# A change to a kernel

A Trainium2 kernel in raw Bass. Each change is traced through the code before it is run; then its result is given, and at the end why.

## The inputs

From the reference program:

~~~python
D_MODEL = 1024
BATCH = 1
SEQ = 1024
DEPTH = 2
DEC_BATCH = 1
DEC_SEQ = 32
PAST_LEN = 512
CHUNK = 64
N_META = 16
Q_BLOCK = 128
N_A = DEPTH // 2
N_B = DEPTH - N_A
A_HEADS = 8
A_HEAD_DIM = 128
A_WIDTH = A_HEADS * A_HEAD_DIM
A_IN = 4 * A_WIDTH + A_HEADS
FORGET_BIAS_INIT = 3.0
B_HEADS = 8
QK_NOPE = 128
QK_ROPE = 64
V_HEAD = 128
KV_LORA = 256
Q_LORA = 384
B_WIDTH = B_HEADS * V_HEAD
B_IN = Q_LORA + B_WIDTH
MLA_SCALE = (QK_NOPE + QK_ROPE) ** -0.5
ROPE_BASE = 10000.0
EPS = 1e-6
NEG = -1e30
kernel_name = 'yoco_fox_mla_streaming_encoder'
_drawn_inputs = setup_inputs
def setup_inputs(seed: int = 0) -> dict:
    key = jax.random.key(seed)
    ks = jax.random.split(key, 22)
    def nrm(k, shape, scale=1.0):
        return scale * jax.random.normal(k, shape, jnp.float32)
    return {
        'x_prompt': nrm(ks[0], (BATCH, SEQ, D_MODEL)),
        'x_sample': nrm(ks[1], (DEC_BATCH, DEC_SEQ, D_MODEL)),
        'cache_fox_k': nrm(ks[2], (N_A, DEC_BATCH, PAST_LEN, A_HEADS, A_HEAD_DIM)),
        'cache_fox_v': nrm(ks[3], (N_A, DEC_BATCH, PAST_LEN, A_HEADS, A_HEAD_DIM)),
        'cache_fox_logf': jax.nn.log_sigmoid(FORGET_BIAS_INIT + nrm(ks[4], (N_A, DEC_BATCH, PAST_LEN, A_HEADS))),
        'cache_mla_ckv': nrm(ks[5], (DEC_BATCH, PAST_LEN, KV_LORA)),
        'cache_mla_krope': nrm(ks[6], (DEC_BATCH, PAST_LEN, QK_ROPE)),
        'meta': nrm(ks[7], (N_META, D_MODEL)),
        'a_norm': 1.0 + nrm(ks[8], (N_A, D_MODEL), 0.02),
        'a_w_in': nrm(ks[9], (N_A, D_MODEL, A_IN), D_MODEL ** -0.5),
        'a_b_forget': FORGET_BIAS_INIT + nrm(ks[10], (N_A, A_HEADS), 0.5),
        'a_w_out': nrm(ks[11], (N_A, A_WIDTH, D_MODEL), A_WIDTH ** -0.5),
        'kv_norm': 1.0 + nrm(ks[12], (D_MODEL,), 0.02),
        'w_dkv': nrm(ks[13], (D_MODEL, KV_LORA + QK_ROPE), D_MODEL ** -0.5),
        'kv_lat_norm': 1.0 + nrm(ks[14], (KV_LORA,), 0.02),
        'w_ukv': nrm(ks[15], (KV_LORA, B_HEADS * (QK_NOPE + V_HEAD)), KV_LORA ** -0.5),
        'b_norm': 1.0 + nrm(ks[16], (N_B, D_MODEL), 0.02),
        'b_w_in': nrm(ks[17], (N_B, D_MODEL, B_IN), D_MODEL ** -0.5),
        'b_q_norm': 1.0 + nrm(ks[18], (N_B, Q_LORA), 0.02),
        'b_w_uq': nrm(ks[19], (N_B, Q_LORA, B_HEADS * (QK_NOPE + QK_ROPE)), Q_LORA ** -0.5),
        'b_w_out': nrm(ks[20], (N_B, B_WIDTH, D_MODEL), B_WIDTH ** -0.5),
        'final_norm': 1.0 + nrm(ks[21], (D_MODEL,), 0.02),
    }
def setup_inputs(seed=0):
    import zlib
    import numpy as np
    out = dict(_drawn_inputs(seed))
    spreads = {}
    factors = {'cache_fox_logf': 3.225,
     'a_norm': 2.97,
     'kv_norm': 2.875,
     'kv_lat_norm': 2.928,
     'b_norm': 8.0,
     'b_q_norm': 8.0,
     'final_norm': 2.748}
    for name, (base, spread) in spreads.items():
        noise = np.random.default_rng([zlib.crc32(name.encode()), seed]).standard_normal(out[name].shape)
        drawn = base * np.exp(spread * noise) if base else spread * noise
        out[name] = __import__('jax').numpy.asarray(drawn.astype(out[name].dtype))
    for name, factor in factors.items():
        out[name] = (out[name] * factor).astype(out[name].dtype)
    return out
~~~

## The kernel

This version passes the check below. Parts that the changes do not touch are left out, as marked.

~~~python
from contextlib import ExitStack
import numpy as np
import concourse.bass as bass
from concourse import mybir
F32 = mybir.dt.float32
F32R = mybir.dt.float32r
BF16 = mybir.dt.bfloat16
ALU = mybir.AluOpType
ACT = mybir.ActivationFunctionType
AX_X = mybir.AxisListType.X
P = 128
D = 1024
KT = D // P
HEADS = 8
DH = 128
N_SAMPLE, N_META, SEQ, PAST = 32, 16, 1024, 512
L = N_META + SEQ
SMALL = N_SAMPLE + N_META
T = SMALL + SEQ
NT = 1 + SEQ // P
# ... lines 21 to 29 left out
CHUNK_W = 358
CHUNKS = [(0, CHUNK_W), (CHUNK_W, CHUNK_W), (2 * CHUNK_W, T - 2 * CHUNK_W)]
GROUPS = [(range(0, 4), 0, SMALL + 3 * P), (range(4, 8), SMALL + 3 * P, 4 * P), (range(8, 9), SMALL + 7 * P, P)]
S9W = (PAST + SMALL) // 2
def tile_cols(t):
    return (0, SMALL) if t == 0 else (SMALL + P * (t - 1), P)
def score_pieces(i):
    end = SMALL + P * (i + 1)
    used = end - N_SAMPLE
    if i == 0:
        return N_SAMPLE, 1, 256, used
    if i < 3:
        return N_SAMPLE, 1, used, used
    if i < 7:
        return N_SAMPLE, 2, used // 2, used
    return end - 3 * 348, 3, 348, 3 * 348
def prob_groups(i):
    blocks = list(range(i + 2))
    return [blocks[n:n + 4] for n in range(0, len(blocks), 4)]
TURNS = [("K", g) for g in range(3)] + [("C", 0), ("S", 0)] + [
    (i, g) for i in range(8) for g in range(len(prob_groups(i)))]
TURNS_PER_BANK = [(len(TURNS) + 1) // 2, len(TURNS) // 2]
# ... lines 52 to 92 stand in the diff
        return n % 2, TURNS_PER_BANK[n % 2] * h + n // 2
    @staticmethod
    def split(use, h):
        return len(SPLIT_TURNS) * h + SPLIT_TURNS.index(use)
# ... lines 97 to 101 left out
        last = pe.matmul(out, ll, rh, start=False, stop=stop and k == n - 1)
    return last
def wait_apart(eng, sem, value, waited):
    eng.wait_ge(sem, value)
    eng.sem_inc(waited, 1)
# ... lines 107 to 112 left out
def attention(nc, m, fox, dram):
    pre = "fox_" if fox else "mla_"
    turns = Turns(fox)
    NKV = NT if fox else NT + NC
    bank = m.bank
    S, PT, O, PJ = bank[0:3], bank[3:5], bank[5], bank[6:8]
    ident = m.ident
    with ExitStack() as st:
# ... lines 121 to 128 left out
        key_hi, key_lo = sb("key_hi", [P, T], F32R), sb("key_lo", [P, T], F32R)
        key_32 = sb("key_32", [P, P])
        query_hi, query_lo = sb("query_hi", [P, T], F32R), sb("query_lo", [P, T], F32R)
        value_hi, value_lo = sb("value_hi", [P, NT, DH], F32R), sb("value_lo", [P, NT, DH], F32R)
        gate = sb("gate", [P, T])
        gate_tanh = sb("gate_tanh", [P, CHUNK_W])
        probs = sb("probs", [P, T])
        probs_s = sb("probs_s", [SMALL, PAST + SMALL])
        pT_hi, pT_lo = sb("pT_hi", [P, NT, 2 * P], F32R), sb("pT_lo", [P, NT, 2 * P], F32R)
# ... lines 138 to 141 left out
        kv_nat, query_32 = m.kv_nat, m.query_32
# ... lines 143 to 153 left out
        proj_full, proj_free = [sem("proj_full0"), sem("proj_full1")], [sem("proj_free0"), sem("proj_free1")]
        turn_full, turn_free = [sem("turn_full0"), sem("turn_full1")], [sem("turn_free0"), sem("turn_free1")]
        turn_rounded = sem("turn_rounded")
        scores_full, max_done, exp_done, probs_ready = sem("scores_full"), sem("max_done"), sem("exp_done"), sem("probs_ready")
        out_full, out_ready, out_stored = sem("out_full"), sem("out_ready"), [sem("out_stored0"), sem("out_stored1")]
        gate_tanhed, gate_ready = sem("gate_tanhed"), sem("gate_ready")
        query_rounded, value_rounded = sem("query_rounded"), sem("value_rounded")
        query_split, value_split = sem("query_split"), sem("value_split")
# ... lines 162 to 166 left out
        pe_waited, dve_waited, pool_waited = sem("pe_waited"), sem("dve_waited"), sem("pool_waited")
# ... lines 168 to 173 left out
        def heads(eng, body):
            with eng.Fori(0, HEADS - 1) as h:
                body(h, False)
            body(HEADS - 1, True)
        FIRST = 1
        started = turn_free + proj_free + out_stored + [exp_done, max_done, out_ready, gate_ready, qg_w_split, out_full]
        @block.tensor
# ... lines 181 to 194 stand in the diff
                    pe.wait_ge(cache_loaded, 32 * h + 32)
                pe.wait_ge(turn_free[b], FIRST + nth)
                for t in range(NC):
                    src = cache_k[:, t, :] if fox else kv_nat[:, NT + t, 0:DH]
                    last = pe.transpose(PT[b][:, P * t:P * t + P], src, ident[:, :])
                last.then_inc(turn_full[b], 1)
            def gate_chunk(h, c):
                b, nth = turns.proj(("gate", c), h)
                col, w = CHUNKS[c]
                if c == 0:
                    pe.wait_ge(qg_w_split, FIRST + h)
                pe.wait_ge(proj_free[b], FIRST + nth)
                three_pass(pe, PJ[b][:, 0:w],
                           [(g_w_hi[:, k, GCOL:GCOL + DH], g_w_lo[:, k, GCOL:GCOL + DH],
                             m.act_hi[:, k, col:col + w], m.act_lo[:, k, col:col + w]) for k in range(KT)]
                           ).then_inc(proj_full[b], 1)
            def small_scores(h):
                pe.wait_ge(exp_done if not fox else max_done, FIRST + NT * h)
                b, nth = turns.turn(("C", 0), h)
                pe.wait_ge(turn_free[b], FIRST + nth + 1)
                pe.wait_ge(query_split, h + 1)
                if not fox:
                    pe.wait_ge(rope_loaded, 16 * h + 16)
                q = query_32[:, 0:SMALL]
                pieces = [(0, 0, S9W, cache_keyT, 0), (1, 0, PAST - S9W, cache_keyT, S9W), (1, PAST - S9W, P, key_32, 0)]
                for b, c, n, keys, kc in pieces:
                    last = pe.matmul(S[b][0:SMALL, c:c + n], q, keys[:, kc:kc + n], start=True, stop=fox)
                    if not fox:
                        hidden = N_SAMPLE if keys is key_32 else n
                        half = hidden // 2
                        for e in (c, c + half):
                            pe.matmul(S[b][0:SMALL, e:e + half], m.mask_meta[0:1, :], m.mask_big[0:1, 0:half], start=False, stop=False)
                        if keys is key_32:
                            pe.matmul(S[b][0:SMALL, c + N_SAMPLE:c + SMALL], m.mask_sample[0:1, :], m.mask_big[0:1, 0:N_META],
                                      start=False, stop=False)
                        rc = kc if keys is key_32 else P + kc
                        last = pe.matmul(S[b][0:SMALL, c:c + n], rope_qs[:, :],
                                         m.rope_k32[0:ROPE, rc:rc + n], start=False, stop=True)
                last.then_inc(scores_full, 1)
            def scores(h, i):
# ... lines 235 to 241 stand in the diff
                    first_bank = 0
                    pe.wait_ge(exp_done if not fox else max_done, FIRST + NT * h + i + 1)
                qc, _ = tile_cols(i + 1)
                for p in range(pieces):
                    out = S[first_bank + p][:, 0:w]
                    k0 = first + p * w
                    last = three_pass(pe, out, [(query_hi[:, qc:qc + P], query_lo[:, qc:qc + P],
                                                 key_hi[:, k0:k0 + w], key_lo[:, k0:k0 + w])], stop=fox)
                    if fox:
                        continue
                    if i == 7 and p == 0:
                        pe.matmul(out[:, 0:4], m.mask_all[0:1, :], m.mask_big[0:1, 0:4], start=False, stop=False)
                    if p == pieces - 1:
                        e = first + used - k0 - 64
                        pe.matmul(out[:, e:e + 64], m.mask_first[0:1, :], m.mask_big[0:1, 0:64], start=False, stop=False)
                    pe.matmul(out, rope_q[:, qc:qc + P], m.rope_k_hi[:, k0:k0 + w], start=False, stop=False)
                    last = pe.matmul(out, rope_q[0:ROPE, qc:qc + P], m.rope_k_lo[0:ROPE, k0:k0 + w], start=False, stop=True)
                last.then_inc(scores_full, 1)
            def turn_small(h):
                b, nth = turns.turn(("S", 0), h)
                pe.wait_ge(probs_ready, NT * h + 1)
                wait_apart(pe, turn_free[b], FIRST + nth, pe_waited)
                for k in range(NC + 1):
                    n = P if k < NC else SMALL
# ... lines 266 to 286 stand in the diff
                    pe.matmul(O[:, 0:P], v, pT_s[:, k, :], start=k == 0, stop=False)
                pe.matmul(O[:, 0:P], value_small[0:SMALL, :], pT_s[0:SMALL, NC, :], start=False, stop=True).then_inc(out_full, 1)
            def values(h, j):
                for g in range(len(prob_groups(2 * j + 1))):
                    b, nth = turns.turn((2 * j + 1, g), h)
                    pe.wait_ge(turn_free[b], FIRST + nth + 1)
                pe.wait_ge(zeroed, h + 1)
                pe.wait_ge(out_ready, FIRST + 5 * h + 1 + j)
                terms = []
                for k in range(2 * j + 3):
                    n = tile_cols(k)[1]
                    terms.append((value_hi[0:n, k, :], value_lo[0:n, k, :], pT_hi[0:n, k, :], pT_lo[0:n, k, :]))
                three_pass(pe, O[:, 0:2 * P], terms).then_inc(out_full, 1)
            def next_kv(h, t):
                b, nth = turns.proj(("next_kv", t), h)
                if t == 0:
                    pe.wait_ge(kv_w_split, h + 1)
                pe.wait_ge(proj_free[b], FIRST + nth)
# ... lines 305 to 312 left out
            def next_q(h, c):
                b, nth = turns.proj(("next_q", c), h)
                col, w = CHUNKS[c]
                if c == 0:
                    pe.wait_ge(qg_w_split, FIRST + h + 1)
                pe.wait_ge(proj_free[b], FIRST + nth)
                three_pass(pe, PJ[b][:, 0:w],
                           [(g_w_hi[:, k, 0:DH], g_w_lo[:, k, 0:DH], m.act_hi[:, k, col:col + w], m.act_lo[:, k, col:col + w])
                            for k in range(KT)]).then_inc(proj_full[b], 1)
# ... lines 322 to 328 stand in the diff
                        gate_chunk(h, n)
                    elif step == "small_scores":
                        small_scores(h)
                    elif step == "scores":
                        scores(h, n)
# ... lines 334 to 340 stand in the diff
                        values(h, n)
                    elif step == "next_kv":
                        next_kv(h, n)
# ... lines 344 to 368 stand in the diff
                act.wait_ge(turn_full[b], nth + 1)
# ... lines 370 to 383 stand in the diff
                                   bias=neg_max[0:SMALL, 0:1], accum_out=row_sum[0:SMALL, 0:1]).then_inc(exp_done, 1)
                else:
# ... lines 386 to 392 stand in the diff
                if fox:
                    act.activation(probs[:, first:first + used], decay[i % 2][:, first:first + used], ACT.Exp, scale=-1.0,
                                   bias=bias, accum_out=total).then_inc(exp_done, 1)
                else:
                    w = min(w, used)
                    act.activation(probs[:, first:first + used].rearrange("p (a b) -> p a b", a=pieces),
                                   m.score_banks(2 if i == 0 else 0, pieces)[:, :, 0:w], ACT.Exp,
                                   bias=bias, accum_out=total).then_inc(exp_done, 1)
            def turn_small(h):
                b, nth = turns.turn(("S", 0), h)
# ... lines 403 to 416 stand in the diff
                    act.wait_ge(value_split, h + 1)
                    if fox:
# ... lines 419 to 422 left out
                n = P if t >= NT else tile_cols(t)[1]
                if fox:
                    act.activation(kv_nat[0:n, t, :], PJ[b][0:n, 0:2 * DH], ACT.Copy, scale=m.rms_rows[0:n, t:t + 1]).then_inc(proj_free[b], 1)
                else:
                    act.activation(kv_nat[0:n, t, :], PJ[b][0:n, 0:2 * DH], ACT.Copy).then_inc(proj_free[b], 1)
# ... lines 428 to 451 stand in the diff
            steps_done = [0]
            def chain(ins, h):
# ... lines 454 to 472 stand in the diff
                b, nth = turns.proj(("gate", c), h)
                col, w = CHUNKS[c]
                dve.wait_ge(proj_full[b], nth + 1)
                dve.tensor_tensor(gate[:, col:col + w], PJ[b][:, 0:w], m.rms_cols[:, col:col + w], ALU.mult).then_inc(proj_free[b], 1)
            def gate_mul(h, c):
                col, w = CHUNKS[c]
# ... lines 479 to 489 stand in the diff
                    wait_apart(dve, decay_ready, NT * h + 1, dve_waited)
                    halves = lambda x: x.rearrange("p (a b) -> p a b", a=2)
                    dve.tensor_tensor_reduce(halves(decay_s[:, :]), src, halves(decay_s[:, :]), 1.0, FMAX,
# ... lines 493 to 500 stand in the diff
                src = m.score_banks(2 if i == 0 else 0, pieces)[:, :, 0:w]
                if fox:
                    wait_apart(dve, decay_ready, NT * h + i + 2, dve_waited)
                    cut = lambda x: x[:, first:first + used].rearrange("p (a b) -> p a b", a=pieces)
                    dve.tensor_tensor_reduce(cut(decay[i % 2]), src, cut(decay[i % 2]), 1.0, FMAX,
# ... lines 506 to 521 stand in the diff
                dve.scalar_tensor_tensor(out=out_buf[:, n % 2, 0:w], in0=O[:, 0:w], scalar=0.5, in1=gate[:, col:col + w],
                                         op0=ALU.mult, op1=ALU.mult).then_inc(out_ready, 1)
            def next_q(h, c):
                b, nth = turns.proj(("next_q", c), h)
                col, w = CHUNKS[c]
                dve.wait_ge(proj_full[b], nth + 1)
                dve.scalar_tensor_tensor(out=query_32[:, col:col + w], in0=PJ[b][:, 0:w], scalar=-FOX_SCALE,
                                         in1=m.rms_cols[:, col:col + w], op0=ALU.mult, op1=ALU.mult).then_inc(proj_free[b], 1)
            def head(h, last):
# ... lines 531 to 557 stand in the diff
        def _(pool):
            pool.memset(pT_hi[:, :, :].bitcast(F32), 0.0)
            pool.memset(pT_lo[:, :, :].bitcast(F32), 0.0)
# ... lines 561 to 564 left out
            pool.memset(probs[:, 0:N_SAMPLE], 0.0).then_inc(pool_step, 1)
# ... lines 566 to 573 left out
            def zero_upper(h):
                wait_apart(pool, out_full, FIRST + 5 * h, pool_waited)
                pool.memset(pT_hi[:, 2:7:2, 0:P].bitcast(F32), 0.0)
                pool.memset(pT_lo[:, 2:7:2, 0:P].bitcast(F32), 0.0).then_inc(zeroed, 1)
            def split_weights(h, stage, hi, lo, done):
                chain(pool.tensor_scalar(hi, stage, 1.0, 0.0, ALU.mult, ALU.add), h)
                pool.tensor_tensor(lo, stage, hi.bitcast(F32), ALU.subtract).then_inc(done, 1)
# ... lines 581 to 640 left out
        def _(sp):
            def store_out(h, n, col, w):
                sp.wait_ge(out_ready, FIRST + 5 * h + n + 1)
                sp.dma_start((dram.gated if fox else dram.gated_b)[bass.ds(h * DH, DH), col:col + w], out_buf[:, n % 2, 0:w]).then_inc(out_stored[n % 2], 16)
# ... lines 645 to 660 left out
            def head(h, last):
# ... lines 662 to 669 left out
                if not last:
                    if fox:
                        load_cache(h + 1)
                    else:
                        sp.wait_ge(value_split, h + 1)
# ... lines 675 to 692 left out
            sp.wait_ge(out_stored[0], FIRST + 16 * 3 * HEADS)
            sp.wait_ge(out_stored[1], FIRST + 16 * 2 * HEADS)
            if fox:
                sp.wait_ge(kv_stored, 96 * HEADS)
def embed(nc, m, dram):
    bank = m.bank
    ident = m.ident
    with ExitStack() as st:
# ... lines 701 to 733 left out
        proj_full, proj_free = [sem("proj_full0"), sem("proj_full1")], [sem("proj_free0"), sem("proj_free1")]
# ... lines 735 to 738 left out
        def _(sp):
            for t in range(NT):
                if t == 0:
                    sp.dma_start(x_nat[0:N_SAMPLE, 0, :], dram.x_sample).then_inc(x_loaded[0], 16)
                    sp.dma_start(x_nat[N_SAMPLE:SMALL, 0, :], dram.meta).then_inc(x_loaded[0], 16)
                    sp.dma_start(ident[:, :], dram.ident).then_inc(const_loaded, 16)
# ... lines 745 to 747 left out
                if t == 3:
                    sp.dma_start(wf[:, :, :], dram.a_w_in[:, 3 * D:3 * D + HEADS].rearrange("(k p) n -> p k n", p=P)).then_inc(f_in_loaded, 16)
# ... lines 750 to 753 left out
            for n, (g, k) in enumerate(parts):
                sp.wait_ge(xt_ready, n + 1)
                _, col, width = GROUPS[g]
                sp.dma_start(dram.resid[P * k:P * k + P, col:col + width], xt[:, n % 3, 0:width]).then_inc(xt_stored[n % 3], 16)
# ... lines 758 to 771 left out
        def _(pool):
# ... lines 773 to 780 left out
            pool.tensor_tensor(wf_lo[:, :, :], wf[:, :, :], wf_hi[:, :, :].bitcast(F32), ALU.subtract).then_inc(wf_split, 1)
            for n, (loaded, hi, lo) in enumerate(((kv_w_loaded, m.kv_w_hi, m.kv_w_lo), (q_w_loaded, m.g_w_hi, m.g_w_lo))):
# ... lines 783 to 785 left out
                pool.tensor_tensor(lo[:, :, :], m.stage[:, :, :], hi[:, :, :].bitcast(F32), ALU.subtract).then_inc(w_split, 1)
        @block.tensor
        def _(pe):
            pe.wait_ge(const_loaded, 32)
            for n, (g, k) in enumerate(parts):
                tiles, col, width = GROUPS[g]
# ... lines 792 to 816 left out
            for t in range(NT):
                c, w = tile_cols(t)
                if t >= 2:
                    pe.wait_ge(proj_free[t % 2], t // 2)
# ... lines 821 to 824 left out
            for c, (col, w) in enumerate(CHUNKS):
                b, nth = (1, 4) if c == 0 else (0, 5) if c == 1 else (1, 5)
                pe.wait_ge(proj_free[b], nth)
# ... lines 828 to 837 left out
        def _(act):
# ... lines 839 to 848 left out
            for n, (g, k) in enumerate(parts):
                tiles, col, width = GROUPS[g]
# ... lines 851 to 860 left out
            for g, (tiles, col, width) in enumerate(GROUPS):
                act.wait_ge(rms_full, g + 1)
                act.activation(m.rms_cols[:, col:col + width], bank[3 + g][:, 0:width], ACT.Copy).then_inc(rms_ready, 1)
            for t in range(NT):
# ... lines 865 to 872 left out
                act.activation(m.kv_nat[0:w, t, :], bank[6 + t % 2][0:w, 0:2 * DH], ACT.Copy,
                               scale=m.rms_rows[0:w, t:t + 1]).then_inc(proj_free[t % 2], 1)
        @block.vector
        def _(dve):
            def part_low(n):
                g, k = parts[n]
                tiles, col, width = GROUPS[g]
# ... lines 880 to 882 left out
                dve.tensor_copy(xt[:, n % 3, 0:width], bank[n % 4][:, 0:width]).then_inc(xt_ready, 1)
                dve.scalar_tensor_tensor(out=m.act_lo[:, k, col:col + width], in0=bank[n % 4][:, 0:width], scalar=a_gain[:, k:k + 1],
                                         in1=m.act_hi[:, k, col:col + width].bitcast(F32), op0=ALU.mult,
                                         op1=ALU.subtract).then_inc(part_free, 1)
            def newton_small():
# ... lines 888 to 895 left out
                for t in range(NT):
                    dve.tensor_scalar(diag[:, t, :], ident[:, :], m.rms_rows[:, t:t + 1], None, ALU.mult).then_inc(diag_ready, 1)
# ... lines 898 to 910 left out
            dve.tensor_copy(log_f[:, T:T + PAST], bank[0][0:HEADS, :]).then_inc(f_step, 1)
# ... lines 912 to 918 left out
            dve.scalar_tensor_tensor(out=f_exp[:, :], in0=f_abs[:, :], scalar=-1.0, in1=f_exp[:, :], op0=ALU.add,
                                     op1=ALU.subtract).then_inc(f_step, 1)
            dve.wait_ge(f_step, 7)
            dve.tensor_tensor(f_exp[:, :], f_exp[:, :], log_f[:, 0:T], ALU.subtract).then_inc(f_step, 1)
# ... lines 923 to 931 left out
            for c, (col, w) in enumerate(CHUNKS):
                b, nth = (1, 4) if c == 0 else (0, 5) if c == 1 else (1, 5)
                dve.wait_ge(proj_full[b], nth + 1)
                dve.scalar_tensor_tensor(out=m.query_32[:, col:col + w], in0=bank[6 + b][:, 0:w], scalar=-FOX_SCALE,
                                         in1=m.rms_cols[:, col:col + w], op0=ALU.mult, op1=ALU.mult).then_inc(proj_free[b], 1)
            dve.wait_ge(f_nat_full, 2)
            dve.tensor_copy(log_f_nat[0:SMALL, 0, :], bank[1][0:SMALL, 0:HEADS])
            dve.tensor_copy(log_f_nat[:, 1:NT, :], bank[1][:, HEADS:NT * HEADS].rearrange("p (t h) -> p t h", h=HEADS)).then_inc(f_step, 1)
# ... lines 940 to 955 left out
        self.ident, self.rotate, self.cos, self.sin, self.masks = a["ident"], a["rotate"], a["cos"], a["sin"], a["masks"]
# ... lines 957 to 966 left out
        self.gated = scratch("gated", [D, T])
# ... lines 968 to 979 left out
def out_projection(nc, m, dram, name, gated_src, w_out, resid_src, resid_dst, final):
    bank = m.bank
    with ExitStack() as st:
# ... lines 983 to 1012 left out
        def _(sp):
# ... lines 1014 to 1051 left out
        def _(pool):
# ... lines 1053 to 1055 left out
            def split(i, q):
                n = 2 * i + q
                wait_apart(pool, w_loaded[q], 16 * i + 16, pool_waited)
                wait_apart(pool, y_full, 6 * i, pool_waited)
                pool.tensor_scalar(w_hi[q][:, :, :], w_in[:, q, :, :], 1.0, 0.0, ALU.mult, ALU.add).then_inc(w_rounded, 1)
                pool.wait_ge(w_rounded, n + 1)
                pool.tensor_tensor(w_lo[q][:, :, :], w_in[:, q, :, :], w_hi[q][:, :, :].bitcast(F32), ALU.subtract).then_inc(w_split, 1)
# ... lines 1063 to 1070 left out
            with pool.Fori(0, PAIRS - 1) as i:
                for q in range(2):
# ... lines 1073 to 1079 left out
                    pool.tensor_tensor(w_lo[q][:, :, :], w_in[:, q, :, :], w_hi[q][:, :, :].bitcast(F32), ALU.subtract).then_inc(w_split, 1)
# ... lines 1081 to 1084 left out
        def _(pe):
# ... lines 1086 to 1115 left out
        def _(act):
            for h in range(HEADS):
                act.wait_ge(o_loaded[h % 2], 16 * (h // 2) + 16)
                act.activation(o_hi[:, h, :], o_in[:, h % 2, :], ACT.Copy).then_inc(o_rounded, 1)
# ... lines 1120 to 1138 left out
        def _(dve):
# ... lines 1140 to 1162 left out
    for c, (col, w) in enumerate(CHUNKS):
        dve.wait_ge(full, c + 1)
        last = dve.tensor_scalar(var[:, col:col + w], banks[c][:, 0:w], 1.0 / n_features, EPS, ALU.mult, ALU.add)
# ... lines 1166 to 1173 left out
def latents(nc, m, dram):
    bank = m.bank
    ident = m.ident
    with ExitStack() as st:
# ... lines 1178 to 1215 left out
        def _(sp):
# ... lines 1217 to 1244 left out
        def _(pool):
# ... lines 1246 to 1275 left out
        def _(pe):
# ... lines 1277 to 1327 left out
        def _(act):
# ... lines 1329 to 1368 left out
        def _(dve):
            count = [0]
# ... lines 1371 to 1436 left out
def queries(nc, m, dram):
    bank = m.bank
    with ExitStack() as st:
# ... lines 1440 to 1473 left out
        def _(sp):
# ... lines 1475 to 1502 left out
        def _(pool):
            count = [0]
# ... lines 1505 to 1508 left out
            def split(n):
                q = n % 2
                pool.wait_ge(w_loaded[q], 16 * KQ * (n // 2) + 16 * KQ)
                if n >= 2:
                    pool.wait_ge(full, USES * (n - 1))
                parts = []
                for k in range(KQ):
                    for c0, c1, s0, s1 in ((0, 2 * DH, 0, DH), (2 * DH, PW, DH, QK_HEAD)):
                        cut = lambda x: x[q][:, k, c0:c1].rearrange("p (a n) -> p a n", a=2)
                        parts.append((stage[q][:, k, :, s0:s1], cut(w_hi), cut(w_lo)))
                for s, hi, lo in parts:
                    last = pool.tensor_scalar(hi, s, 1.0, 0.0, ALU.mult, ALU.add)
                chain(last)
                for s, hi, lo in parts:
                    last = pool.tensor_tensor(lo, s, hi.bitcast(F32), ALU.subtract)
                last.then_inc(w_split, 1)
# ... lines 1525 to 1559 left out
        def _(pe):
# ... lines 1561 to 1589 left out
        def _(act):
# ... lines 1591 to 1605 left out
        def _(dve):
# ... lines 1607 to 1640 left out
def final_norm(nc, m, dram):
    ident = m.ident
    with ExitStack() as st:
# ... lines 1644 to 1655 left out
        gain_loaded, turned, squared, mean, root, step = sem("gain_loaded"), sem("turned"), sem("squared"), sem("mean"), sem("root"), sem("step")
# ... lines 1657 to 1659 left out
        def banks(t, n):
            return m.psum[0:n, 2 * (t % RING):2 * (t % RING) + 2, :]
        def rows(x, n):
            return x.rearrange("p (a b) -> p a b", a=2)
        @block.sync
        def _(sp):
# ... lines 1666 to 1675 left out
        def _(pe):
# ... lines 1677 to 1684 left out
        def _(act):
# ... lines 1686 to 1703 left out
        def _(dve):
# ... lines 1705 to 1734 left out
        m.bank = [m.psum[:, b, :] for b in range(8)]
        m.score_banks = lambda first, n: m.psum[:, first:first + n, :]
        m.ident = m.sbuf(whole, "ident", [P, P])
# ... lines 1738 to 1831 left out
~~~

## The check

Each version is built for the chip and then run in the instruction-level simulator with its race detector on. The run must end, and the outputs must be finite and agree with the reference within bounds. A version can fail by a data race, a semaphore race, a deadlock, NaN or inf, wrong values, a read of memory that it has not written, or a refusal by the build. The simulator fills memory that was never written with NaN and refuses most reads of bytes that still belong to an earlier tile.

## Change 1, to the kernel above

~~~diff
--- before.py
+++ after.py
@@ -52,41 +52,55 @@
 SPLIT_TURNS = [u for u in TURNS if u[0] not in ("C", "S")]
 def head_steps(fox, last):
     if fox:
-        fill = {1: ["g1"], 2: ["g2", "m1"], 3: ["m2", "k0"], 4: ["k1", "k2"], 5: ["k3", "k4"],
-                6: ["k5", "k6"], 7: ["k7", "k8"], 8: ["q0", "q1", "q2"]}
+        fill = {"start": "g1", 0: "k0", 1: "g2", 2: "k1", 3: "k2", 4: "k3 k4", 5: "k5", 6: "k6 k7", "end": "k8 q0", "after": "q1 q2"}
     else:
-        fill = {1: ["g1"], 2: ["g2", "m1", "k0"], 3: ["m2", "k1", "k2"], 4: ["k3", "k4"], 5: ["k5", "k6"],
-                6: ["k7", "k8"], 7: ["k9", "k10"], 8: ["k11", "k12"]}
-    def filled(i):
-        return [("gate", int(f[1:])) if f[0] == "g" else ("gate_mul", int(f[1:])) if f[0] == "m" else
-                ("next_kv", int(f[1:])) if f[0] == "k" else ("next_q", int(f[1:]))
-                for f in fill[i] if not (last and f[0] in "kq")]
-    steps = [("turn_keys", 0), ("turn_cache", 0), ("gate", 0), ("small_scores", 0), ("scores", 0), ("gate_mul", 0)]
-    steps += [("turn_small", 0), ("turn_probs", 0), ("scores", 1), ("small_values", 0)]
-    for i in range(1, 8):
-        steps += filled(i) + [("turn_probs", i)]
+        fill = {"start": "g1", 0: "", 1: "k0", 2: "g2", 3: "k1", 4: "k2 k3 k4 k5", 5: "k6 k7", 6: "k8 k9 k10", "end": "k11 k12", "after": ""}
+    kinds = {"g": "gate", "k": "next_kv", "q": "next_q"}
+    def filled(slot):
+        return [(kinds[f[0]], int(f[1:])) for f in fill[slot].split() if not (last and f[0] in "kq")]
+    def gate_done(c):
+        return [("gate_tanh", c), ("gate_mul", c)]
+    steps = [("turn_keys", 0), ("turn_keys", 1), ("gate", 0), ("split_query", 0), ("turn_keys", 2), ("turn_cache", 0),
+             ("small_scores", 0), ("scores", 0), ("small_max", 0), ("max", 0), ("small_exp", 0), ("exp", 0),
+             ("small_rescale", 0), ("rescale", 0)]
+    steps += gate_done(0) + [("split_values", 0)] + filled("start") + [("turn_small", 0)]
+    for i in range(8):
+        groups = len(prob_groups(i))
+        steps += [("turn_probs", (i, g)) for g in range(min(groups, 2))]
         if i < 7:
-            steps += [("scores", i + 1)]
-        if i % 2 and i < 7:
+            steps += [("scores", i + 1), ("max", i + 1)]
+        if i == 1:
+            steps += gate_done(1) + [("gated", 0)]
+        if i in (2, 4, 6):
+            steps += [("gated", i // 2)]
+        if i == 4:
+            steps += gate_done(2)
+        steps += [("turn_probs", (i, g)) for g in range(2, groups)]
+        if i < 7:
+            steps += [("exp", i + 1), ("rescale", i + 1)]
+        if i == 0:
+            steps += [("small_values", 0)]
+        steps += filled(i if i < 7 else "end")
+        if i % 2:
             steps += [("values", i // 2)]
-    return steps + filled(8) + [("values", 3)]
+    return steps + filled("after") + [("gated", 4)]
 class Turns:
     def __init__(self, fox):
-        self.steps = head_steps(fox, False)
-        proj = [s for s in self.steps if s[0] in ("gate", "next_kv", "next_q")]
-        self.proj_bank, self.proj_nth, seen = {}, {}, [0, 0]
-        for n, s in enumerate(proj):
-            b = n % 2
-            self.proj_bank[s], self.proj_nth[s] = b, seen[b]
-            seen[b] += 1
-        self.proj_per_head = seen
+        self.tables = {}
+        for last in (False, True):
+            banks, seen = {}, [0, 0]
+            for n, s in enumerate(s for s in head_steps(fox, last) if s[0] in ("gate", "next_kv", "next_q")):
+                banks[s] = (n % 2, seen[n % 2])
+                seen[n % 2] += 1
+            self.tables[last] = banks
+            if not last:
+                self.proj_per_head = seen
     def proj(self, step, h):
-        b = self.proj_bank[step]
-        return b, self.proj_per_head[b] * h + self.proj_nth[step]
-    def after_next(self, h):
-        kv = [s for s in self.proj_bank if s[0] != "gate"]
-        return [(b, 1 + max(self.proj(s, 0)[1] for s in kv if self.proj_bank[s] == b) + self.proj_per_head[b] * h)
-                for b in range(2)]
+        b, nth = self.tables[isinstance(h, int) and h == HEADS - 1][step]
+        return b, self.proj_per_head[b] * h + nth
+    def after_next_kv(self, h):
+        return [(b, 1 + max(nth for s, (bank, nth) in self.tables[False].items() if s[0] == "next_kv" and bank == b)
+                 + self.proj_per_head[b] * h) for b in range(2)]
     @staticmethod
     def turn(use, h):
         n = TURNS.index(use)
@@ -181,14 +195,14 @@
         def _(pe):
             for first in started:
                 pe.sem_inc(first, FIRST)
-            def turn_keys(h):
-                for g, (tiles, col, width) in enumerate(GROUPS):
-                    b, nth = turns.turn(("K", g), h)
-                    wait_apart(pe, turn_free[b], FIRST + nth, pe_waited)
-                    for t in tiles:
-                        c, n = tile_cols(t)
-                        last = pe.transpose(PT[b][:, c - col:c - col + n], kv_nat[0:n, t, 0:DH], ident[0:n, 0:n])
-                    last.then_inc(turn_full[b], 1)
+            def turn_keys(h, g):
+                tiles, col, width = GROUPS[g]
+                b, nth = turns.turn(("K", g), h)
+                wait_apart(pe, turn_free[b], FIRST + nth, pe_waited)
+                for t in tiles:
+                    c, n = tile_cols(t)
+                    last = pe.transpose(PT[b][:, c - col:c - col + n], kv_nat[0:n, t, 0:DH], ident[0:n, 0:n])
+                last.then_inc(turn_full[b], 1)
             def turn_cache(h):
                 b, nth = turns.turn(("C", 0), h)
                 if fox:
@@ -235,7 +249,10 @@
                 first, pieces, w, used = score_pieces(i)
                 if i == 0:
                     first_bank = 2
-                    pe.wait_ge(value_split, h + 1)
+                    pe.wait_ge(query_split, h + 1)
+                    for g in range(3):
+                        b, nth = turns.turn(("K", g), h)
+                        pe.wait_ge(turn_free[b], FIRST + nth + 1)
                     if not fox:
                         pe.wait_ge(rope_split_loaded, 16 * h + 16)
                 else:
@@ -266,21 +283,21 @@
                     last = pe.transpose(PT[b][0:n, SMALL * k:SMALL * k + SMALL], probs_s[:, P * k:P * k + n],
                                         ident[0:SMALL, 0:SMALL])
                 last.then_inc(turn_full[b], 1)
-            def turn_probs(h, i):
-                for g, blocks in enumerate(prob_groups(i)):
-                    b, nth = turns.turn((i, g), h)
-                    if g == 0:
-                        pe.wait_ge(probs_ready, NT * h + i + 2)
-                        wait_apart(pe, turn_free[b], FIRST + nth, pe_waited)
-                    else:
-                        pe.wait_ge(turn_free[b], FIRST + nth)
-                    for s, k in enumerate(blocks):
-                        c, n = tile_cols(k)
-                        last = pe.transpose(PT[b][0:n, P * s:P * s + P], probs[:, c:c + n], ident[:, :])
-                    last.then_inc(turn_full[b], 1)
+            def turn_probs(h, i, g):
+                b, nth = turns.turn((i, g), h)
+                if g == 0:
+                    pe.wait_ge(probs_ready, NT * h + i + 2)
+                    wait_apart(pe, turn_free[b], FIRST + nth, pe_waited)
+                else:
+                    pe.wait_ge(turn_free[b], FIRST + nth)
+                for s, k in enumerate(prob_groups(i)[g]):
+                    c, n = tile_cols(k)
+                    last = pe.transpose(PT[b][0:n, P * s:P * s + P], probs[:, c:c + n], ident[:, :])
+                last.then_inc(turn_full[b], 1)
             def small_values(h):
                 b, nth = turns.turn(("S", 0), h)
                 pe.wait_ge(turn_free[b], FIRST + nth + 1)
+                pe.wait_ge(value_split, h + 1)
                 pe.wait_ge(out_ready, FIRST + 5 * h)
                 for k in range(NC):
                     v = cache_v[:, k, :] if fox else kv_nat[:, NT + k, DH:2 * DH]
@@ -322,7 +339,7 @@
             def head(h, last):
                 for step, n in head_steps(fox, last):
                     if step == "turn_keys":
-                        turn_keys(h)
+                        turn_keys(h, n)
                     elif step == "turn_cache":
                         turn_cache(h)
                     elif step == "gate":
@@ -334,7 +351,7 @@
                     elif step == "turn_small":
                         turn_small(h)
                     elif step == "turn_probs":
-                        turn_probs(h, n)
+                        turn_probs(h, *n)
                     elif step == "small_values":
                         small_values(h)
                     elif step == "values":
@@ -344,25 +361,30 @@
                     elif step == "next_q":
                         next_q(h, n)
                 if not last:
-                    for b, count in turns.after_next(h):
+                    for b, count in turns.after_next_kv(h):
                         pe.wait_ge(proj_free[b], FIRST + count)
             heads(pe, head)
         @block.scalar
         def _(act):
-            def turn_keys(h):
-                if fox:
+            def turn_keys(h, g):
+                if g == 0:
+                    for b in range(2):
+                        act.wait_ge(proj_free[b], FIRST + turns.proj_per_head[b] * h)
+                if fox and g == 0:
                     for dst_p, dst_s, col in ((dram.new_k_prompt, dram.new_k_sample, 0), (dram.new_v_prompt, dram.new_v_sample, DH)):
                         act.dma_start(dst_s[:, bass.ds(h * DH, DH)], kv_nat[0:N_SAMPLE, 0, col:col + DH]).then_inc(kv_stored, 16)
                         act.dma_start(dst_p[0:N_META, bass.ds(h * DH, DH)], kv_nat[N_SAMPLE:SMALL, 0, col:col + DH]).then_inc(kv_stored, 16)
                         act.dma_start(dst_p[N_META:L, bass.ds(h * DH, DH)].rearrange("(t p) d -> p t d", p=P),
                                       kv_nat[:, 1:NT, col:col + DH]).then_inc(kv_stored, 16)
-                for g, (tiles, col, width) in enumerate(GROUPS):
-                    b, nth = turns.turn(("K", g), h)
-                    act.wait_ge(turn_full[b], nth + 1)
-                    act.activation(key_hi[:, col:col + width], PT[b][:, 0:width], ACT.Copy).then_inc(turn_rounded, 1)
+                tiles, col, width = GROUPS[g]
+                b, nth = turns.turn(("K", g), h)
+                act.wait_ge(turn_full[b], nth + 1)
+                act.activation(key_hi[:, col:col + width], PT[b][:, 0:width], ACT.Copy).then_inc(turn_rounded, 1)
+            def split_query(h):
                 if not fox:
                     act.wait_ge(q_loaded, 16 * h + 16)
                 act.activation(query_hi[:, :], query_32[:, :], ACT.Copy).then_inc(query_rounded, 1)
+            def split_values(h):
                 act.activation(value_hi[:, :, :], kv_nat[:, 0:NT, DH:2 * DH], ACT.Copy).then_inc(value_rounded, 1)
             def turn_cache(h):
                 b, nth = turns.turn(("C", 0), h)
@@ -370,14 +392,13 @@
                 act.wait_ge(out_stored[0], FIRST + 16 * 3 * h)
                 act.wait_ge(out_stored[1], FIRST + 16 * 2 * h)
                 act.activation(cache_keyT[:, :], PT[b][:, :], ACT.Copy).then_inc(turn_free[b], 1)
-            def gate_chunk(h, c):
-                w = CHUNKS[c][1]
-                col = CHUNKS[c][0]
+            def gate_tanh_chunk(h, c):
+                col, w = CHUNKS[c]
                 b, nth = turns.proj(("gate", c), h)
                 act.wait_ge(proj_free[b], FIRST + nth + 1)
                 act.wait_ge(gate_ready, FIRST + 3 * h + c)
                 act.activation(gate_tanh[:, 0:w], gate[:, col:col + w], ACT.Tanh, scale=0.5).then_inc(gate_tanhed, 1)
-            def small_scores(h):
+            def small_exp(h):
                 act.wait_ge(max_done, FIRST + NT * h + 1)
                 if fox:
                     act.activation(probs_s[:, :], decay_s[:, :], ACT.Exp, scale=-1.0,
@@ -386,7 +407,7 @@
                     src = m.score_banks(0, 2)[0:SMALL, :, 0:S9W]
                     act.activation(probs_s[:, :].rearrange("p (a b) -> p a b", a=2), src, ACT.Exp,
                                    bias=neg_max[0:SMALL, 0:1], accum_out=row_sum[0:SMALL, 0:1]).then_inc(exp_done, 1)
-            def scores(h, i):
+            def exp(h, i):
                 first, pieces, w, used = score_pieces(i)
                 act.wait_ge(max_done, FIRST + NT * h + i + 2)
                 bias, total = neg_max[:, i + 1:i + 2], row_sum[:, i + 1:i + 2]
@@ -403,14 +424,13 @@
                 act.wait_ge(turn_full[b], nth + 1)
                 act.activation(pT_s[:, :, 0:SMALL], PT[b][:, 0:SMALL * (NC + 1)].rearrange("p (a b) -> p a b", b=SMALL),
                                ACT.Copy).then_inc(turn_free[b], 1)
-            def turn_probs(h, i):
-                q = P * (i % 2)
-                for g, blocks in enumerate(prob_groups(i)):
-                    b, nth = turns.turn((i, g), h)
-                    n = len(blocks)
-                    act.wait_ge(turn_full[b], nth + 1)
-                    act.activation(pT_hi[:, blocks[0]:blocks[0] + n, q:q + P],
-                                   PT[b][:, 0:P * n].rearrange("p (a b) -> p a b", b=P), ACT.Copy).then_inc(turn_rounded, 1)
+            def turn_probs(h, i, g):
+                q, blocks = P * (i % 2), prob_groups(i)[g]
+                b, nth = turns.turn((i, g), h)
+                n = len(blocks)
+                act.wait_ge(turn_full[b], nth + 1)
+                act.activation(pT_hi[:, blocks[0]:blocks[0] + n, q:q + P],
+                               PT[b][:, 0:P * n].rearrange("p (a b) -> p a b", b=P), ACT.Copy).then_inc(turn_rounded, 1)
             def next_kv(h, t):
                 b, nth = turns.proj(("next_kv", t), h)
                 if t == 0:
@@ -428,24 +448,25 @@
             def head(h, last):
                 for step, n in head_steps(fox, last):
                     if step == "turn_keys":
-                        turn_keys(h)
+                        turn_keys(h, n)
+                    elif step == "split_query":
+                        split_query(h)
+                    elif step == "split_values":
+                        split_values(h)
                     elif step == "turn_cache":
                         turn_cache(h)
-                    elif step == "gate":
-                        gate_chunk(h, n)
-                    elif step == "small_scores":
-                        small_scores(h)
-                    elif step == "scores":
-                        scores(h, n)
+                    elif step == "gate_tanh":
+                        gate_tanh_chunk(h, n)
+                    elif step == "small_exp":
+                        small_exp(h)
+                    elif step == "exp":
+                        exp(h, n)
                     elif step == "turn_small":
                         turn_small(h)
                     elif step == "turn_probs":
-                        turn_probs(h, n)
+                        turn_probs(h, *n)
                     elif step == "next_kv":
                         next_kv(h, n)
-                if not last:
-                    for b, count in turns.after_next(h):
-                        act.wait_ge(proj_free[b], FIRST + count)
             heads(act, head)
         @block.vector
         def _(dve):
@@ -454,19 +475,21 @@
                 ins.then_inc(vec_step, 1)
                 steps_done[0] += 1
                 dve.wait_ge(vec_step, STEPS * h + steps_done[0])
-            def turn_keys(h):
-                for g, (tiles, col, width) in enumerate(GROUPS):
-                    b, nth = turns.turn(("K", g), h)
-                    dve.wait_ge(turn_rounded, turns.split(("K", g), h) + 1)
-                    if g == 0:
-                        dve.tensor_copy(key_32[:, :], PT[b][:, 0:P])
-                    dve.tensor_tensor(key_lo[:, col:col + width], PT[b][:, 0:width],
-                                      key_hi[:, col:col + width].bitcast(F32), ALU.subtract).then_inc(turn_free[b], 1)
+            def turn_keys(h, g):
+                tiles, col, width = GROUPS[g]
+                b, nth = turns.turn(("K", g), h)
+                dve.wait_ge(turn_rounded, turns.split(("K", g), h) + 1)
+                if g == 0:
+                    dve.tensor_copy(key_32[:, :], PT[b][:, 0:P])
+                dve.tensor_tensor(key_lo[:, col:col + width], PT[b][:, 0:width],
+                                  key_hi[:, col:col + width].bitcast(F32), ALU.subtract).then_inc(turn_free[b], 1)
+            def split_query(h):
                 dve.wait_ge(query_rounded, h + 1)
                 dve.tensor_tensor(query_lo[:, :], query_32[:, :], query_hi[:, :].bitcast(F32), ALU.subtract).then_inc(query_split, 1)
+            def split_values(h):
+                dve.wait_ge(value_rounded, h + 1)
                 if fox:
                     dve.tensor_copy(value_small[0:SMALL, :], kv_nat[0:SMALL, 0, DH:2 * DH])
-                dve.wait_ge(value_rounded, h + 1)
                 dve.tensor_tensor(value_lo[:, :, :], kv_nat[:, 0:NT, DH:2 * DH], value_hi[:, :, :].bitcast(F32),
                                   ALU.subtract).then_inc(value_split, 1)
             def gate_chunk(h, c):
@@ -479,11 +502,15 @@
                 dve.wait_ge(gate_tanhed, 3 * h + c + 1)
                 dve.scalar_tensor_tensor(out=gate[:, col:col + w], in0=gate_tanh[:, 0:w], scalar=1.0, in1=gate[:, col:col + w],
                                          op0=ALU.add, op1=ALU.mult).then_inc(gate_ready, 1)
-            def rescale(h, n, prob, rows):
+            def rescale(h, n):
+                rows, prob = SMALL, probs_s[:, :]
+                if n:
+                    first, _, _, used = score_pieces(n - 1)
+                    rows, prob = P, probs[:, first:first + used]
                 dve.wait_ge(exp_done, FIRST + NT * h + n + 1)
                 chain(dve.reciprocal(row_inv[0:rows, n:n + 1], row_sum[0:rows, n:n + 1]), h)
                 dve.tensor_scalar(prob, prob, row_inv[0:rows, n:n + 1], None, ALU.mult).then_inc(probs_ready, 1)
-            def small_scores(h):
+            def small_max(h):
                 dve.wait_ge(scores_full, NT * h + 1)
                 src = m.score_banks(0, 2)[0:SMALL, :, 0:S9W]
                 if fox:
@@ -493,8 +520,7 @@
                                              ALU.add, ALU.min, neg_max[0:SMALL, 0:1]).then_inc(max_done, 1)
                 else:
                     dve.tensor_reduce(neg_max[0:SMALL, 0:1], src, mybir.AxisListType.XY, ALU.max, negate=True).then_inc(max_done, 1)
-                rescale(h, 0, probs_s[:, :], SMALL)
-            def scores(h, i):
+            def row_max(h, i):
                 first, pieces, w, used = score_pieces(i)
                 w = min(w, used)
                 dve.wait_ge(scores_full, NT * h + i + 2)
@@ -506,16 +532,15 @@
                                              ALU.add, ALU.min, neg_max[:, i + 1:i + 2]).then_inc(max_done, 1)
                 else:
                     dve.tensor_reduce(neg_max[:, i + 1:i + 2], src, mybir.AxisListType.XY, ALU.max, negate=True).then_inc(max_done, 1)
-                rescale(h, i + 1, probs[:, first:first + used], P)
-            def turn_probs(h, i):
-                q = P * (i % 2)
-                for g, blocks in enumerate(prob_groups(i)):
-                    b, nth = turns.turn((i, g), h)
-                    k, n = blocks[0], len(blocks)
-                    dve.wait_ge(turn_rounded, turns.split((i, g), h) + 1)
-                    dve.tensor_tensor(pT_lo[:, k:k + n, q:q + P], PT[b][:, 0:P * n].rearrange("p (a b) -> p a b", b=P),
-                                      pT_hi[:, k:k + n, q:q + P].bitcast(F32), ALU.subtract).then_inc(turn_free[b], 1)
-            def gated(h, n, col, w):
+            def turn_probs(h, i, g):
+                q, blocks = P * (i % 2), prob_groups(i)[g]
+                b, nth = turns.turn((i, g), h)
+                k, n = blocks[0], len(blocks)
+                dve.wait_ge(turn_rounded, turns.split((i, g), h) + 1)
+                dve.tensor_tensor(pT_lo[:, k:k + n, q:q + P], PT[b][:, 0:P * n].rearrange("p (a b) -> p a b", b=P),
+                                  pT_hi[:, k:k + n, q:q + P].bitcast(F32), ALU.subtract).then_inc(turn_free[b], 1)
+            def gated(h, n):
+                col, w = (0, SMALL) if n == 0 else (SMALL + 2 * P * (n - 1), 2 * P)
                 dve.wait_ge(out_full, FIRST + 5 * h + n + 1)
                 dve.wait_ge(gate_ready, FIRST + 3 * h + (1, 1, 2, 3, 3)[n])
                 dve.wait_ge(out_stored[n % 2], FIRST + 16 * ((3, 2)[n % 2] * h + n // 2))
@@ -531,27 +556,30 @@
                 steps_done[0] = 0
                 for step, n in head_steps(fox, last):
                     if step == "turn_keys":
-                        turn_keys(h)
+                        turn_keys(h, n)
+                    elif step == "split_query":
+                        split_query(h)
+                    elif step == "split_values":
+                        split_values(h)
                     elif step == "gate":
                         gate_chunk(h, n)
                     elif step == "gate_mul":
                         gate_mul(h, n)
-                    elif step == "small_scores":
-                        small_scores(h)
-                    elif step == "scores":
-                        scores(h, n)
+                    elif step == "small_max":
+                        small_max(h)
+                    elif step == "max":
+                        row_max(h, n)
+                    elif step == "small_rescale":
+                        rescale(h, 0)
+                    elif step == "rescale":
+                        rescale(h, n + 1)
                     elif step == "turn_probs":
-                        turn_probs(h, n)
-                    elif step == "small_values":
-                        gated(h, 0, 0, SMALL)
-                    elif step == "values":
-                        gated(h, n + 1, SMALL + 2 * P * n, 2 * P)
+                        turn_probs(h, *n)
+                    elif step == "gated":
+                        gated(h, n)
                     elif step == "next_q":
                         next_q(h, n)
                 assert steps_done[0] == STEPS
-                if not last:
-                    for b, count in turns.after_next(h):
-                        dve.wait_ge(proj_free[b], FIRST + count)
             STEPS = NT
             heads(dve, head)
         @block.gpsimd
~~~

### Trace

1. Hunks in order.
- `head_steps`: new step order. `turn_keys` and `turn_probs` go per group, and there are new steps `split_query`, `split_values`, `max`, `exp`, `rescale`, `gate_tanh` and `gated`.
- `Turns`: separate `PJ` bank tables for last and non-last heads; `after_next_kv` counts only `next_kv`.
- PE: `scores(h,0)` trades its `value_split` wait for `query_split` and the three K turns. `small_values` gains the `value_split` wait. The end-of-head wait covers kv only.
- ACT: a `proj_free` wait opens the head and the end wait goes. `split_query` and `split_values` are separate steps.
- DVE: splits and `rescale` are separate, `gated` computes its own columns, and the end-of-head `proj_free` wait is removed.

2. Order for a fox head that is not last: K0, K1, gate0, split_query, K2, C, small_scores, scores0, small_max, max0, small_exp, exp0, small_rescale, rescale0, tanh0, mul0, split_values, g1, S. Then:
- i=0: T(0,0), scores1, max1, exp1, rescale1, small_values, k0.
- i=1: T(1,0), scores2, max2, tanh1, mul1, gated0, exp2, rescale2, g2, values0.
- i=2: T(2,0), scores3, gated1, exp3, k1.
- i=3: two turns, scores4, exp4, k2, values1.
- i=4: gate_done(2), gated2.
- i=7: three turns, k8, q0, values3, q1, q2, gated4.

3. Projection banks, fox: g0, g1, k0, g2, k1..k8, q0, q1, q2 gives 15 steps.
- Bank 0 holds g0(0), k0(1), k1(2), k3, k5, k7(5), q0(6), q2(7), so 8 per head.
- Bank 1 holds g1(0), g2(1), k2(2), k4, k6, k8(5), q1(6), so 7 per head.
- In the last head g2 moves to bank 0 as nth 1. All three engines read the same table, since `HEADS - 1` is a Python int. The PE wait `FIRST + 8*7 + 1` is met by g0's release.
- `after_next_kv` gives 6 and 6, covering k7 and k8.
- MLA: g0, g1, k0, k1 and g2 appear in the order g0, g1, k0, g2, k1..k12, 16 steps, 8 per bank. The counts agree on all engines.

4. Does ACT read `query_32` or `kv_nat` of the next head early? `act.wait_ge(proj_free[b], FIRST + turns.proj_per_head[b] * h)` at K0 covers every release of head h-1, including q1, q2 and k8. For h=0 the value is FIRST, set by PE. DVE `split_query` follows `query_rounded`, which follows that wait, so the removed DVE wait is replaced. PE `small_scores` waits `query_split`. Closed.

5. `value_hi` and `value_lo` against `values(h-1,3)`. ACT `split_values` follows exp0, which follows max0, `scores_full` and PE scores0. Scores0 is issued after values3. The Trainium skill, "TensorE: Matmul & The Clock Gate", states that matmuls start and end in program order, so the overwrite is ordered. The readers come after `pe.wait_ge(value_split, h + 1)` in `small_values`. ACT `next_kv` at t=0 waits `value_split` before it overwrites `kv_nat`.

6. `scores(h,0)` reads `key_hi` and `key_lo` over columns 32 to 288. TURNS indices are K0=0 (b0, n0), K1=1 (b1, n0), K2=2 (b0, n1), C=3 (b1, n1), S=4 (b0, n2), (0,0)=5 (b1, n2), (1,0)=6 (b0, n3). The waits for `FIRST + nth + 1` on all three K groups cover the key writes. The program order of turns still matches TURNS, so `turn_rounded` counts hold.

7. `probs` overwritten by exp(i+1) against the PE transposes of turn i.
- Groups 0 and 1: ACT `turn_probs` waits `turn_full` before exp(i+1).
- Group 2 exists for i+2 > 8, so only i=7, which has no following exp.
- Across heads, exp0 follows ACT T(7,2).
- rescale(i+1) follows `exp_done`.
Closed by the `turn_full` waits.

8. Score banks. `scores(h,i)` for i≥1 waits `max_done` (fox) or `exp_done` (MLA) at `FIRST + NT*h + i + 1`, which is the release for scores i-1. `small_scores` waits `FIRST + NT*h`, which covers scores7 of the previous head and so bank 2 as well. These counts are unchanged.

9. `pT_hi` and `pT_lo` against `values`.
- T(2j+2) on ACT waits `turn_full`, and its transpose follows values(j) on PE, so that hazard is ordered.
- `values(j)` waits only on turns of 2j+1. DVE runs T(2j) earlier, so those waits cover it too.
- `zero_upper(h)` waits `out_full` at `FIRST + 5h` and clears blocks 2, 4 and 6, columns 0:P. T(2,0) writes block 2, columns 0:P, after values0, which waits `zeroed`. Ordered.

10. The O bank and deadlock.
- `small_values` waits `out_ready` at `FIRST + 5h`, which is gated4 of h-1, the last DVE step. It precedes everything in head h on DVE.
- values0 needs gated0, at i=1 on DVE, before g2. values1 needs gated1 (i=2), values2 needs gated2 (i=4), values3 needs gated3 (i=6). Each is earlier in the common step list.
- `gated` needs `gate_ready` offsets (1,1,2,3,3). gated2 needs 2 (mul1, i=1) and gated3 needs 3 (mul2, i=4).
- Columns: gated1 covers 48 to 304, below 358. gated2 covers 304 to 560, below 716.
- PE `gate_chunk(h,0)` needs `qg_w_split` at `FIRST + h`, the same split that q0 of h-1 needed in fox.
- ACT `turn_cache` waits for all stores of h-1, which follow gated4. No printed wait points forward in the list.

11. `gate` rewritten by DVE g0 of head h+1 after gated4 of head h. Both are on DVE and gated4 only reads `gate`. Between them, DVE K0 waits `turn_rounded`, which traces to ACT's `proj_free` wait. That wait covers q2, which comes before gated4, so no semaphore chain includes gated4. In the old order `values 3`, and hence gated4, was also last on DVE before the next head. There gate0 followed the K turns and both splits, likewise with no `out_ready` wait. The two share no bytes: gated4 reads columns 816 to 1072 of `gate` and g0 writes columns 0 to 358. The Trainium skill, "PSUM — Partial Sum Buffer", calls the VectorE queue strict FIFO.

12. Is `gate_mul` ordered after `gate_chunk`? It waits `gate_tanhed`, and ACT waited `proj_free` at nth+1 before the tanh. Reuse of `gate_tanh` is held by `gate_ready` at `FIRST + 3h + c`.

13. `value_small` copy: now after `value_rounded`, so after `small_values(h-1)`. It carries no increment of its own and is covered by the next DVE instruction's `value_split`. Likewise `key_32` is covered by `turn_free`.

14. In fox, q0 on DVE overwrites `query_32`. It follows `proj_full`, which follows `small_scores` on PE. Ordered.

15. Most of the Pool code is left out, with the calls of the weight splits and `decay`; so is the definition of `value_small` for MLA. So are SP's `load_cache`, q and rope loads, and ACT's `kv_stored` wait. k0 now comes earlier (i=0) and g2 at i=1. Any waits there on `proj_full` or `proj_free` counts cannot be checked against the new bank order.

16. No printed line shows a fault. The riskiest new access is ACT and DVE reading `query_32` without the old end-of-head wait, and `act.wait_ge(proj_free[b], FIRST + turns.proj_per_head[b] * h)` closes it. The remaining risk lies in the unprinted Pool and SP waits and in the semaphore counts shared by ACT and DVE. A pass is forecast.

Verdict before the run: it passes the check (chance of passing: 62 in 100).

### Result

The version passed the check.

## Why change 1 passed

A near version failed with a data race:

~~~text
RaceCondition: Single-core race (core 0)
READ(fox_value_small) without proper synchronization with prior op WRITE(fox_value_small) which is DVE instruction #98, but this READ is only synchronized with DVE instructions through #96.
Prior Instruction I-2394 : DVE TensorCopy wait:S[fox_value_rounded]>=R[DVE_tmp_2355] out=[dt.float32@fox_value_small_set:[[128, 48], [1, 128]]] in=[dt.float32@kv_nat_set+128:[[2304, 48], [1, 128]]] 
[cut]
~~~

From that version to this one:

~~~diff
--- before.py
+++ after.py
@@ -298,4 +298,5 @@
                 b, nth = turns.turn(("S", 0), h)
                 pe.wait_ge(turn_free[b], FIRST + nth + 1)
+                pe.wait_ge(value_split, h + 1)
                 pe.wait_ge(out_ready, FIRST + 5 * h)
                 for k in range(NC):
@@ -308,6 +309,4 @@
                     pe.wait_ge(turn_free[b], FIRST + nth + 1)
                 pe.wait_ge(zeroed, h + 1)
-                if j == 0:
-                    pe.wait_ge(value_split, h + 1)
                 pe.wait_ge(out_ready, FIRST + 5 * h + 1 + j)
                 terms = []
~~~

The change moves the value split out of `turn_keys` into its own step, `split_values`, and removes `pe.wait_ge(value_split, h + 1)` from `scores(h, 0)`. In the earlier passing kernel that wait came before every PE read of `value_small`, `value_hi` and `value_lo`. Now the first such read in a head is the last matmul of `small_values`, which takes `value_small[0:SMALL, :]`. In fox, DVE writes it with the `tensor_copy` in `split_values`, and the subtract that follows increments `value_split`.

The rule, from the code and the message: with no barrier between them, a PE read of bytes that DVE wrote needs a wait, its own or passed on through another engine, on a DVE increment at or after that write. The other waits in `small_values` do not give it. `turn_free[b]` for the S turn is raised by ACT, and `out_ready` at `FIRST + 5 * h` marks the previous head. The added `pe.wait_ge(value_split, h + 1)` in `small_values` closes the gap, and it also covers the later `values`.

The near version waited only in `values` at `j == 0`, which comes after `small_values`. Its message names the write (I-2394, DVE TensorCopy into `fox_value_small`, #98) and a read synchronised only through #96. The reading instruction is cut from the message; the last `small_values` matmul is the only printed reader of `value_small`. The pass settles the simulator only; a chip was not run.

The trace in hindsight. Steps 5 and 13 decided it: they place the readers after `pe.wait_ge(value_split, h + 1)` in `small_values`.

Step 10 holds in "It precedes everything in head h on DVE". Step 10 says `qg_w_split` at `FIRST + h` is what q0 of h-1 needed, which recounts correctly. Step 3's banks recount as 8 and 7 (fox), 8 and 8 (MLA). Step 2 is false in the order at i=4: `head_steps` adds gated2 before `gate_done(2)`, not after it. This is harmless, since gated2 needs only `gate_ready` offset 2, which mul1 gives at i=1.

Step 15 left the Pool and SP waits open as left-out lines; the pass settles them for the simulator. Step 11's pair did not need DVE queue order: gated4 reads columns 816 to 1072 of `gate` and g0 writes columns 0 to 358. Step 16 ranked `query_32` riskiest; the near run exposed `value_small`.

To carry over. When a reordering of steps takes a wait such as `value_split` off an early PE step, list every buffer that wait covered and put it before the first reader in the new order, here `small_values`, not only before the bulk reader `values`.
